# A change to a kernel

A Trainium2 kernel in Tile for eight cores. Each change is traced through the code before it is run; then its result is given, and at the end why.

## The inputs

From the reference program:

~~~python
D_MODEL = 1024
BATCH = 1
SEQ = 1024
DEPTH = 1
N_HEADS = 8
HEAD_DIM = 64
N_KV_HEADS = 2
GROUP = N_HEADS // N_KV_HEADS
ATTN_WIDTH = N_HEADS * HEAD_DIM
KV_WIDTH = 2 * N_KV_HEADS * HEAD_DIM
N_NSA_BRANCHES = 3
CMP_BLOCK = 32
CMP_STRIDE = 16
CMP_HIDDEN = 64
SEL_BLOCK = 64
SEL_TOP_N = 16
WINDOW = 512
Q_BLOCK = 128
POOL_GROUPS = 4
POOL_GROUP_DIM = 128
POOL_WIDTH = POOL_GROUPS * POOL_GROUP_DIM
POOL_WINDOWS = (2, 4, 8, 16)
N_MIXERS = 2
D_FF = 4 * D_MODEL
IN_WIDTH = ATTN_WIDTH + N_NSA_BRANCHES * KV_WIDTH + N_NSA_BRANCHES * N_HEADS + POOL_WIDTH + N_MIXERS * D_MODEL
EPS = 1e-6
NEG = -1e30
FORCE = 1e6
kernel_name = "nsa_pool_gated_hybrid"
_drawn_inputs = setup_float32
def setup_float32(seed: int = 0) -> dict:
    key = jax.random.key(0)
    ks = jax.random.split(key, 16)
    def nrm(k, shape, fan_in):
        return jax.random.normal(k, shape, jnp.float32) * (fan_in ** -0.5)
    def gain(k, shape):
        return 1.0 + 0.02 * jax.random.normal(k, shape, jnp.float32)
    return {
        "x": jax.random.normal(ks[0], (BATCH, SEQ, D_MODEL), jnp.float32),
        "norm1_g": gain(ks[1], (DEPTH, D_MODEL)),
        "w_in": nrm(ks[2], (DEPTH, D_MODEL, IN_WIDTH), D_MODEL),
        "cmp_pe": 0.02 * jax.random.normal(ks[3], (DEPTH, 2, CMP_BLOCK, HEAD_DIM), jnp.float32),
        "cmp_w1": nrm(ks[4], (DEPTH, 2, CMP_BLOCK, HEAD_DIM, CMP_HIDDEN), CMP_BLOCK * HEAD_DIM),
        "cmp_w2": nrm(ks[5], (DEPTH, 2, CMP_HIDDEN, HEAD_DIM), CMP_HIDDEN),
        "w_attn_proj": nrm(ks[6], (DEPTH, ATTN_WIDTH, D_MODEL), ATTN_WIDTH),
        "w_pool": nrm(ks[7], (DEPTH, POOL_GROUPS, POOL_GROUP_DIM, POOL_GROUP_DIM), POOL_GROUP_DIM),
        "pool_scale": gain(ks[8], (DEPTH, POOL_WIDTH)),
        "w_pool_proj": nrm(ks[9], (DEPTH, POOL_WIDTH, D_MODEL), POOL_WIDTH),
        "w_out": nrm(ks[10], (DEPTH, D_MODEL, D_MODEL), D_MODEL),
        "norm2_g": gain(ks[11], (DEPTH, D_MODEL)),
        "w_ff1": nrm(ks[12], (DEPTH, D_MODEL, D_FF), D_MODEL),
        "w_ff2": nrm(ks[13], (DEPTH, D_FF, D_MODEL), D_FF),
        "final_g": gain(ks[14], (D_MODEL,)),
    }
def setup_float32(seed=0):
    import zlib
    import numpy as np
    out = dict(_drawn_inputs(seed))
    spreads = {}
    factors = {'norm1_g': 4.742,
     'cmp_pe': 200.0,
     'pool_scale': 18.338,
     'norm2_g': 13.312,
     'final_g': 23.653}
    for name, (base, spread) in spreads.items():
        noise = np.random.default_rng([zlib.crc32(name.encode()), seed]).standard_normal(out[name].shape)
        drawn = base * np.exp(spread * noise) if base else spread * noise
        out[name] = __import__('jax').numpy.asarray(drawn.astype(out[name].dtype))
    for name, factor in factors.items():
        out[name] = (out[name] * factor).astype(out[name].dtype)
    return out
def setup_inputs():
    return {k: jnp.asarray(v).astype(jnp.bfloat16) for k, v in setup_float32(0).items()}
~~~

## The kernel

This version passes the check below. Parts that the changes do not touch are left out, as marked.

~~~python
from concourse import mybir
import concourse.bass as bass
from concourse.kernels.custom_comms.operand import DstId, remote_transfer
from concourse.libnrt import (
    TRN2_NUM_CORES_PER_NODE as NODE,
    PhysicalAddress,
    get_dma_mask_from_physical,
    logical_to_physical_core_id,
)
BF = mybir.dt.bfloat16
F32 = mybir.dt.float32
ALU = mybir.AluOpType
ACT = mybir.ActivationFunctionType
AX = mybir.AxisListType
ALL = [list(range(8))]
NEGM = -1e30
def input_shard_spec():
    return {"x": (None, ("core_a", "core_b", "hbm"), None)}
def kernel(tc, ins, outs):
    nc = tc.nc
    x_d = ins["x"][0]
    w_in_d = ins["w_in"][0].rearrange("(ko p) c -> p ko c", p=128)
    out_d = outs[0][0]
    from contextlib import ExitStack
    with ExitStack() as es:
        sb = es.enter_context(tc.sbuf_pool(name="sb", bufs=1))
        wp = es.enter_context(tc.sbuf_pool(name="wp", bufs=5))
# ... lines 28 to 30 left out
        pf = es.enter_context(tc.psum_pool(name="pf", bufs=1))
        e1s = es.enter_context(ExitStack())
        e1 = e1s.enter_context(tc.sbuf_pool(name="e1", bufs=1))
        def big():
            return pb.tile([128, 1024], F32, name="big")
        def mm1(dt=F32):
            if dt == BF:
                return pm.tile([128, 1024], BF, name="mm1")
            return pm.tile([128, 512], F32, name="mm1")
        def one(pool, name, dt=F32):
            return pool.tile([128, 1024 if dt == BF else 512], dt, name=name)
        chain = []
        gate = []
        def sync_dep(inst, on, why):
            tc.add_manual_dep(inst.ins, on.ins.name,
                              mybir.DependencyInfo(mybir.DependencyClass.Sync, mybir.DependencyReason.DATA),
                              reason=why)
        def load(out, in_, depth=4):
            i = nc.sync.dma_start(out=out, in_=in_)
            if len(chain) >= depth:
                sync_dep(i, chain[-depth], "load pacing")
            if gate:
                sync_dep(i, gate.pop(), "exchange first")
            chain.append(i)
            return i
# ... lines 56 to 59 left out
        zeros = sb.tile([128, 512], BF, name="zeros")
        nc.vector.memset(zeros[:], 0.0)
        warm = sb.tile([128, 1], F32, name="warm")
        nc.scalar.activation(warm[:], zeros[:, 0:1], ACT.Tanh)
        x_sb = sb.tile([128, 1024], BF, name="x_sb")
        nc.sync.dma_start(out=x_sb[:], in_=x_d)
        gv = sb.tile([20, 128], BF, name="gv")
        nc.sync.dma_start(out=gv[0:8, :], in_=ins["norm1_g"][0].rearrange("(a b) -> a b", b=128))
        wa = e1.tile([128, 8, 1304], BF, name="wa")
# ... lines 69 to 72 left out
        pe_sb = sb.tile([32, 2, 64], BF, name="pe_sb")
        nc.sync.dma_start(out=pe_sb[:], in_=ins["cmp_pe"][0].rearrange("b l d -> l b d"))
        wpi = sb.tile([128, 8, 512], BF, name="wpi")
        w1 = sb.tile([128, 32, 64], BF, name="w1")
        w2 = sb.tile([128, 64], BF, name="w2")
        w1v = ins["cmp_w1"][0].rearrange("b l d h -> b d l h")
        def keep_warm(n):
            t = one(pf, "fill")
            for _ in range(n):
                nc.tensor.matmul(t[:, 0:512], lhsT=zeros[:, 0:128], rhs=zeros[:], start=True, stop=True)
        keep_warm(4)
        ident = sb.tile([128, 128], BF, name="ident")
        ones = sb.tile([128, 128], BF, name="ones")
        mhalf = sb.tile([128, 1], F32, name="mhalf")
        ii = e1.tile([128, 8, 2], F32, name="ii")
        aug = e1.tile([128, 3, 8, 64], BF, name="aug")
        QKt = sb.tile([128, 8, 400], BF, name="QKt")
        QK = QKt[:, :, 0:384].rearrange("p r (a b) -> p r a b", a=3)
        KC = sb.tile([128, 64], BF, name="KC")
        Tsend = e1.tile([64, 8, 400], BF, name="Tsend")
        Ts = Tsend[:, :, 0:384].rearrange("p r (a b) -> p r a b", a=3)
        Csend = e1.tile([128, 8, 128], BF, name="Csend")
        Nsend = e1.tile([128, 8, 134], BF, name="Nsend")
        C = sb.tile([128, 8, 128], BF, name="C")
        N = sb.tile([128, 8, 134], BF, name="N")
# ... lines 98 to 103 left out
        nc.gpsimd.affine_select(out=ident[:], in_=ones[:], pattern=[[-1, 128]], compare_op=ALU.is_equal,
                                fill=0.0, base=0, channel_multiplier=1)
# ... lines 106 to 119 left out
        def aug_T(k):
            t = one(po, "ops", BF) if k == 2 else mm1(BF)
            tv = t[:].rearrange("p (a b) -> p a b", a=8)
            for j in range(8):
                nc.tensor.transpose(tv[64:128, j, :], aug[:, k, j, :], ident[:])
            augT.append(tv)
        aug_T(0)
        aug_T(1)
        gT = sb.tile([128, 20], F32, name="gT")
        sq = e1.tile([128, 1024], BF, name="sq_junk")
        ss = e1.tile([128, 2], F32, name="ss_n1")
# ... lines 131 to 133 left out
        rs1 = e1.tile([128, 1], F32, name="rs_n1")
# ... lines 135 to 138 left out
        xs = e1.tile([128, 1024], BF, name="xs_n1")
        nc.vector.tensor_scalar(xs[:], x_sb[:], rs1[:], None, op0=ALU.mult)
        hT = sb.tile([128, 8, 128], BF, name="hT_n1")
        tg = one(po, "ops", BF)
        nc.tensor.transpose(tg[:, 0:8], gv[0:8, :], ident[0:8, 0:8])
        ta = pb.tile([128, 2048], BF, name="big")[:, 0:640].rearrange("p (a b) -> p a b", a=5)
# ... lines 145 to 154 left out
        tri = sb.tile([128, 128], BF, name="tri")
        nc.gpsimd.affine_select(out=tri[:], in_=zeros[:, 0:128], pattern=[[-1, 128]], compare_op=ALU.is_ge,
                                fill=NEGM, base=0, channel_multiplier=1)
        edg = sb.tile([128, 128], BF, name="edg")
        nc.gpsimd.affine_select(out=edg[:], in_=zeros[:, 0:128], pattern=[[1, 128]], compare_op=ALU.is_gt,
                                fill=NEGM, base=0, channel_multiplier=-1)
        dsel = sb.tile([128, 8], BF, name="dsel")
# ... lines 162 to 165 left out
        nc.gpsimd.affine_select(out=KC[64:128, :], in_=ones[64:128, 0:64], pattern=[[-1, 64]], compare_op=ALU.is_equal,
                                fill=0.0, base=-1, channel_multiplier=1)
        nc.gpsimd.iota(KC[64:65, :], pattern=[[16, 64]], base=32, channel_multiplier=0,
                       allow_small_or_imprecise_dtypes=True)
        nc.gpsimd.memset(KC[64:65, 63:64], NEGM)
        QC = sb.tile([128, 1024], BF, name="QC")
        for b in range(2):
            nc.gpsimd.affine_select(out=QC[64:128, b * 512:(b + 1) * 512], in_=zeros[64:128, :], pattern=[[1, 512]],
                                    compare_op=ALU.is_ge, fill=NEGM, base=512 * b - 15, channel_multiplier=-16)
        nc.gpsimd.memset(QC[64:65, :], 1.0)
        VC = sb.tile([128, 65], BF, name="VC")
        nc.gpsimd.memset(VC[:, 64:65], 1.0)
        mx = [sb.tile([128, 2, 8], F32, name=f"mx{i}") for i in range(4)]
        for i in range(4):
            nc.gpsimd.memset(mx[i][:], 0.0)
        def proj_T(t, n, cols):
            for k in range(8):
                nc.tensor.matmul(t[:, n * 128:(n + 1) * 128], lhsT=cols(k), rhs=hT[:, k, :],
                                 start=(k == 0), stop=(k == 7))
            return t[:, n * 128:(n + 1) * 128]
        def put(g, out, in_):
            return (nc.scalar.copy if g else nc.vector.tensor_copy)(out, in_)
        def cols(c):
            return lambda k: wa[:, k, c:c + 128]
        gth = e1.tile([128, 24], F32, name="gth")
        def proj_V(br):
            t = one(po, "ops") if br else one(pf, "fill")
            c, n = ((896, 128), (1152, 152))[br]
            for k in range(8):
                nc.tensor.matmul(t[:, 0:n], lhsT=hT[:, k, :], rhs=wa[:, k, c:c + n], start=(k == 0), stop=(k == 7))
            if br:
                nc.scalar.activation(gth[:], t[:, 128:152], ACT.Tanh, scale=0.5)
            for g in range(2):
                put(br and not g, Nsend[:, 4 * g:4 * g + 4, br * 65:br * 65 + 64],
                    t[:, g * 64:(g + 1) * 64].unsqueeze(1).to_broadcast([128, 4, 64]))
        Kc = e1.tile([64, 2, 2, 128], BF, name="Kc")
        for br in range(2):
# ... lines 203 to 205 left out
        for g in range(2):
            nc.vector.tensor_copy(Ts[:, 4 * g:4 * g + 4, 1:3, :],
                                  Kc[:, g, :, :].unsqueeze(1).to_broadcast([64, 4, 2, 128]))
        for a in range(2):
            t = big()
# ... lines 211 to 214 left out
            for z in range(2):
                dst = Ts[:, 4 * a + z:4 * a + 4:2, 0, :]
                if z:
                    lastT = nc.scalar.activation(dst, tv[z * 64:z * 64 + 64], ACT.Copy, scale=0.125)
                else:
                    nc.vector.tensor_scalar(dst, tv[z * 64:z * 64 + 64], 0.125, None, op0=ALU.mult)
        proj_V(0)
        Cc = e1.tile([128, 2, 128], BF, name="Cc")
# ... lines 223 to 226 left out
        for g in range(2):
            lastC = nc.vector.tensor_copy(Csend[:, 4 * g:4 * g + 4, :], Cc[:, g, :].unsqueeze(1).to_broadcast([128, 4, 128]))
        proj_V(1)
        keep_warm(6)
        lastN = nc.vector.tensor_scalar(Nsend[:, :, 130:133], gth[:].rearrange("p (h b) -> p h b", b=3), 0.5, 0.5,
                                        op0=ALU.mult, op1=ALU.add)
        with tc.collective(replica_groups=ALL, shared_outs=[QKt[0:64], C[:], N[:]], sems=3) as cc:
            pat = "R p S f -> S p R f"
            cc.remote_dma_broadcast_einops(QKt[0:64], Tsend[:], remote_sem=cc.sems[2], rearrange=pat)
            cc.remote_dma_broadcast_einops(C[:], Csend[:], remote_sem=cc.sems[0], rearrange=pat)
            cc.remote_dma_broadcast_einops(N[:], Nsend[:], remote_sem=cc.sems[1], rearrange=pat)
            cc.wait_inc(cc.sems[2], 16, acquire=[QKt[0:64]])
            cc.wait_inc(cc.sems[0], 16, acquire=[C[:]])
            cc.wait_inc(cc.sems[1], 16, acquire=[N[:]])
        gate.append(lastC)
        load(w1[0:64, :, :], w1v[0], depth=9)
        gate.append(lastN)
        load(w1[64:128, :, :], w1v[1], depth=9)
        load(w2[:], ins["cmp_w2"][0].rearrange("b h e -> (b h) e"), depth=9)
        for q in range(2):
            load(wpi[:, q * 4:q * 4 + 4, :], w_in_d[:, q * 4:q * 4 + 4, 1304:1816], depth=3)
        u = sb.tile([128, 512], BF, name="u")
        uall = sb.tile([128, 8, 64], BF, name="uall")
        us = sb.tile([128, 8, 64], BF, name="us")
        uh = sb.tile([128, 64], BF, name="uh")
        def u_proj():
            t = one(pf, "fill")
            for h in range(2):
                for k in range(h * 4, h * 4 + 4):
                    nc.tensor.matmul(t[:], lhsT=hT[:, k, :], rhs=wpi[:, k, :], start=(k == 0), stop=(k == 7))
                yield
            nc.scalar.copy(u[:], t[:])
            yield
            t = one(pf, "fill")
            for g in range(4):
                nc.tensor.matmul(t[:, g * 16:(g + 1) * 16], lhsT=u[:, g * 128:(g + 1) * 128], rhs=bhs[:, g, :],
                                 start=True, stop=True)
            nc.scalar.copy(uh[:], t[:, 0:64])
            with tc.collective(replica_groups=ALL, shared_outs=[uall[:]], sems=1) as cc:
                cc.remote_dma_broadcast_einops(uall[:], uh[:], remote_sem=cc.sems[0], repeat="R p f -> S p R f")
                cc.wait_inc(cc.sems[0], 16, acquire=[uall[:]])
        WIN = (2, 4, 8, 16)
        rec = sb.tile([128, 16], BF, name="rec")
        for c in range(16):
            nc.gpsimd.memset(rec[:, c:c + 1], 1.0 / (c + 1))
        bms = sb.tile([128, 4, 128], BF, name="bms")
        bm0 = sb.tile([128, 4, 16], BF, name="bm0")
        bhs = sb.tile([128, 4, 16], BF, name="bhs")
        nc.gpsimd.memset(bhs[:], 0.0)
        for g, w in enumerate(WIN):
            nc.gpsimd.memset(bhs[96:128, g, :], 1.0 / w)
            nc.gpsimd.affine_select(out=bhs[96:128, g, :], in_=bhs[96:128, g, :], pattern=[[-1, 16]],
                                    compare_op=ALU.is_ge, fill=0.0, base=w - 1 - 32, channel_multiplier=1)
        two = sb.tile([128, 128], BF, name="two")
        nc.gpsimd.tensor_scalar(two[:], ident[:], 2.0, None, op0=ALU.mult)
        def bands():
            for g, w in enumerate(WIN):
                nc.gpsimd.memset(bms[:, g, :], 1.0 / w)
                nc.gpsimd.memset(bm0[:, g, :], 1.0 / w)
                nc.gpsimd.tensor_copy(bm0[:, g, 0:w], rec[:, 0:w])
                for b_, n in ((bms, 128), (bm0, 16)):
                    nc.gpsimd.affine_select(out=b_[:, g, :], in_=b_[:, g, :], pattern=[[1, n]],
                                            compare_op=ALU.is_ge, fill=0.0, base=0, channel_multiplier=-1)
                    nc.gpsimd.affine_select(out=b_[:, g, :], in_=b_[:, g, :], pattern=[[-1, n]],
                                            compare_op=ALU.is_ge, fill=0.0, base=w - 1, channel_multiplier=1)
                    nc.gpsimd.tensor_tensor(b_[:, g, :], b_[:, g, :], ident[:, 0:n], op=ALU.subtract)
            nc.gpsimd.tensor_tensor(bm0[:], bm0[:], bms[:, :, 0:16], op=ALU.subtract)
        self_ = sb.tile([128, 9], F32, name="self_")
        def select():
            for b in range(2):
                nc.vector.tensor_copy(self_[b * 64:b * 64 + 64, :], QKt[0:64, 0, 385:394])
            nc.vector.scalar_tensor_tensor(bms[:, :, 0:16], bm0[:], self_[:, 8:9], bms[:, :, 0:16], op0=ALU.mult,
                                           op1=ALU.add)
            nc.vector.tensor_tensor(us[:], uall[:], self_[:, 0:8].unsqueeze(2).to_broadcast([128, 8, 64]), op=ALU.mult)
        wpl = sb.tile([128, 4, 128], BF, name="wpl")
        wpp = sb.tile([128, 4, 1024], BF, name="wpp")
        wap = sb.tile([128, 4, 1024], BF, name="wap")
        wmg = []
        for m in (1, 0):
            w = wp.tile([128, 8, 1024], BF, name="wbig")
            for q in range(8):
                c = 1816 + m * 1024 + (q // 2) * 256
                k = q % 2 * 4
                load(w[:, k:k + 4, (q // 2) * 256:(q // 2 + 1) * 256], w_in_d[:, k:k + 4, c:c + 256])
            wmg.append(w)
            if m:
                load(wpl[:], ins["w_pool"][0].rearrange("g c d -> c g d"))
                for q in range(4):
                    load(wpp[:, q:q + 1, :],
                         ins["w_pool_proj"][0].rearrange("(g c) d -> c g d", c=128)[:, q:q + 1, :])
        for q in range(4):
            load(wap[:, q:q + 1, :], ins["w_attn_proj"][0].rearrange("(g c) d -> c g d", c=128)[:, q:q + 1, :])
        def load_big(src_fn, name="wbig"):
            w = wp.tile([128, 8, 1024], BF, name=name)
            for q in range(8):
                load(w[:, q:q + 1, :], src_fn(q))
            return w
        wo = load_big(lambda q: ins["w_out"][0].rearrange("(ko p) c -> p ko c", p=128)[:, q:q + 1, :])
# ... lines 325 to 327 left out
        fg = sb.tile([128, 1024], BF, name="fg")
        load(fg[:], ins["final_g"][:].unsqueeze(0).to_broadcast([128, 1024]))
        wf2 = [wp.tile([128, 8, 1024], BF, name="wbig") for _ in range(4)]
        PC = ((0, 512), (512, 768), (768, 1024))
        for c0, c1 in PC:
            n = 1024 // (c1 - c0)
            for m in range(4):
                for q in range(8 // n):
                    load(wf2[m][:, q * n:(q + 1) * n, c0:c1], f2v[:, m * 8 + q * n:m * 8 + (q + 1) * n, c0:c1])
        e1s.close()
        e2s = es.enter_context(ExitStack())
        e2 = e2s.enter_context(tc.sbuf_pool(name="e2", bufs=1, reuse_waits="tile"))
        Cf = C[:].rearrange("p r t -> p (r t)")
        hg = e2.tile([128, 64], BF, name="hg")
        nc.vector.memset(hg[:, 63:64], 0.0)
        peb = sb.tile([128, 1], F32, name="peb")
        def compress():
            t = mm1()
            for b in range(2):
                p = slice(b * 64, b * 64 + 64)
                for l in range(32):
                    nc.tensor.matmul(t[p, 64:65], lhsT=w1[p, l, :], rhs=peT[p, l:l + 1], start=(l == 0), stop=(l == 31))
            nc.scalar.copy(peb[:], t[:, 64:65])
            yield
            t = mm1()
            for l in range(32):
                for b in range(2):
                    p = slice(b * 64, b * 64 + 64)
                    nc.tensor.matmul(t[p, 0:63], lhsT=w1[p, l, :], rhs=Cf[p, l:l + 993:16], start=(l == 0),
                                     stop=(l == 31))
            hx = e2.tile([128, 64], F32, name="hx")
            nc.scalar.activation(hx[:, 0:63], t[:, 0:63], ACT.Identity, bias=peb[:])
            yield
            h2_ = e2.tile([128, 64], F32, name="h2_")
            nc.vector.tensor_tensor(h2_[:, 0:63], hx[:, 0:63], hx[:, 0:63], op=ALU.mult)
            nc.vector.tensor_scalar(h2_[:, 0:63], h2_[:, 0:63], 0.044715, 1.0, op0=ALU.mult, op1=ALU.add)
            nc.vector.tensor_tensor(h2_[:, 0:63], h2_[:, 0:63], hx[:, 0:63], op=ALU.mult)
            nc.scalar.activation(h2_[:, 0:63], h2_[:, 0:63], ACT.Tanh, scale=0.7978845608028654)
            yield
            nc.vector.scalar_tensor_tensor(hg[:, 0:63], h2_[:, 0:63], 1.0, hx[:, 0:63], op0=ALU.add, op1=ALU.mult)
            yield
            t = mm1()
            nc.tensor.matmul(t[0:64, 0:64], lhsT=w2[0:64, :], rhs=hg[0:64, :], start=True, stop=True)
            t2 = mm1()
            for z in range(2):
                nc.tensor.matmul(t2[z * 64:z * 64 + 64, 64:128], lhsT=hg[64:128, :], rhs=w2[64:128, :], start=True,
                                 stop=True)
            nc.scalar.activation(KC[0:64, :], t[0:64, 0:64], ACT.Copy, scale=0.5)
            nc.scalar.activation(VC[:, 0:64], t2[:, 64:128], ACT.Copy, scale=0.5)
            yield
        slope = sb.tile([128, 1], F32, name="slope")
        nc.vector.tensor_copy(slope[64:68, :], QKt[0:4, 0, 384:385])
        nc.vector.tensor_scalar(QK[64:68, :, 0, :], QK[64:68, :, 0, :], slope[64:68, :], None, op0=ALU.mult)
        KR = 128
        def q_cmp():
            nc.vector.tensor_copy(QC[0:64, :].rearrange("p (a b) -> p a b", a=8), QK[0:64, :, 0, :])
            nc.vector.tensor_scalar(QC[64:65, :], QC[64:65, :], slope[64:65, :], None, op0=ALU.mult)
        o_all = sb.tile([128, 8, 64], BF, name="o_all")
        ocw = e2.tile([128, 8, 64], F32, name="ocw")
        def cmp_attn():
            S = big()
            for i in range(8):
                nc.tensor.matmul(S[:, i * 64:(i + 1) * 64], lhsT=QC[:, i * 128:(i + 1) * 128], rhs=KC[:], start=True,
                                 stop=True)
            Sv = S[:, 0:512].rearrange("p (a b) -> p a b", a=8)
            mc = e2.tile([128, 8], F32, name="mc")
            nc.vector.tensor_reduce(mc[:], Sv, axis=AX.X, op=ALU.max)
            nc.vector.tensor_scalar(mc[:], mc[:], -1e20, None, op0=ALU.max)
            sc = e2.tile([128, 8, 64], F32, name="sc")
            nc.vector.tensor_tensor(sc[:], Sv, mc[:].unsqueeze(2).to_broadcast([128, 8, 64]), op=ALU.subtract)
            Pc = e2.tile([128, 512], BF, name="Pc")
            nc.scalar.activation(Pc[:], sc[:].rearrange("p a b -> p (a b)"), ACT.Exp)
            yield
            yield
            t = mm1(BF)
            for a in range(4):
                nc.tensor.transpose(t[:, a * 128:(a + 1) * 128], Pc[:, a * 128:(a + 1) * 128], ident[:])
            PcT = e2.tile([128, 4, 128], BF, name="PcT")
            nc.scalar.copy(PcT[:].rearrange("p a b -> p (a b)"), t[:, 0:512])
            yield
            ob = [big()[:, 0:512].rearrange("p (a b) -> p a b", a=4) for _ in range(2)]
            for i in range(8):
                z = i % 2
                nc.tensor.matmul(ob[z][:, i // 2, 0:65], lhsT=PcT[z * 64:z * 64 + 64, i // 2, :],
                                 rhs=VC[z * 64:z * 64 + 64, :], start=True, stop=True)
            rc = e2.tile([128, 8], F32, name="rc")
            for z in range(2):
                nc.vector.tensor_scalar(rc[:, z::2], ob[z][:, :, 64], 1e-30, None, op0=ALU.max)
            nc.vector.reciprocal(rc[:], rc[:])
            nc.vector.tensor_tensor(rc[:], rc[:], N[:, :, 130], op=ALU.mult)
            for z in range(2):
                nc.vector.tensor_tensor(ocw[:, z::2, :], ob[z][:, :, 0:64],
                                        rc[:, z::2].unsqueeze(2).to_broadcast([128, 4, 64]), op=ALU.mult)
        def max_pass(hf):
            for jj in range(2):
                i = hf * 2 + jj
                for br in range(2):
                    k0 = 0 if br == 0 else max(0, i - 4)
                    S = big()
                    n = i + 1 - k0
                    for c0 in range(0, n, 4):
                        cn = min(4, n - c0)
                        last = c0 + cn == n
                        edge = br == 1 and c0 == 0 and i >= 4
                        nc.tensor.matmul(S[:, c0 * 128:(c0 + cn) * 128], lhsT=QK[0:KR, i, 0, :],
                                         rhs=QK[0:KR, k0 + c0:k0 + c0 + cn, 1 + br, :], start=True,
                                         stop=not (last or edge))
                        if last:
                            nc.tensor.matmul(S[:, (n - 1) * 128:n * 128], lhsT=ident[:], rhs=tri[:], start=False,
                                             stop=not edge)
                        if edge:
                            nc.tensor.matmul(S[:, 0:128], lhsT=ident[:], rhs=edg[:], start=False, stop=True)
                    nc.vector.tensor_reduce(mx[hf][:, br, i:i + 1], S[:, 0:n * 128], axis=AX.X, op=ALU.max)
                    yield
            nm = sb.tile([128, 16], BF, name=f"nm{hf}")
            nc.vector.tensor_scalar(nm[:], mx[hf][:].rearrange("p a b -> p (a b)"), -1e20, -1.0, op0=ALU.max,
                                    op1=ALU.mult)
            t = mm1(BF)
            nc.tensor.transpose(t[96:112, 0:128], nm[:], ident[:], tile_position=(0, 96))
            nc.vector.tensor_tensor(
                QK[96:112, hf * 2:hf * 2 + 2, 0, :],
                t[96:112, 0:128].unsqueeze(1).to_broadcast([16, 2, 128]),
                dsel[96:112, hf * 2:hf * 2 + 2].unsqueeze(2).to_broadcast([16, 2, 128]), op=ALU.mult)
            yield
        wsum = []
        last_pv = [None]
        def exp_pass(hf):
            q_lo = hf * 2
            got = []
            for br in range(2):
                segs = []
                for kt in range(0, q_lo + 2):
                    a = max(kt, q_lo)
                    b = q_lo + 1 if br == 0 else min(q_lo + 1, kt + 4)
                    if a <= b:
                        segs.append((kt, a, b + 1))
                banks = []
                for s in sorted(segs, key=lambda s: s[1] - s[2]):
                    for bk in banks:
                        if sum(z[2] - z[1] for z in bk) + s[2] - s[1] <= 4:
                            bk.append(s)
                            break
                    else:
                        banks.append([s])
                P = e2.tile([128, len(banks) * 512], BF, name=f"P{hf}{br}")
                where = {}
                for b0, bk in enumerate(banks):
                    S = mm1()
                    off = 0
                    for kt, a, b in bk:
                        n = (b - a) * 128
                        diag = a == kt
                        edge = br == 1 and b - 1 == kt + 4
                        nc.tensor.matmul(S[:, off:off + n], lhsT=QK[0:KR, kt, 1 + br, :],
                                         rhs=QK[0:KR, a:b, 0, :], start=True, stop=not (diag or edge))
                        if diag:
                            nc.tensor.matmul(S[:, off:off + 128], lhsT=tri[:], rhs=ident[:], start=False,
                                             stop=not edge)
                        if edge:
                            nc.tensor.matmul(S[:, off + n - 128:off + n], lhsT=edg[:], rhs=ident[:], start=False,
                                             stop=True)
                        for i in range(a, b):
                            o = b0 * 512 + off + (i - a) * 128
                            where[(kt, i)] = P[:, o:o + 128]
                        off += n
                    nc.scalar.activation(P[:, b0 * 512:b0 * 512 + off], S[:, 0:off], ACT.Exp)
                    yield
                got.append(where)
            ops = one(po, "ops")
            ov = ops[:, 0:260].rearrange("p (a b c) -> p a b c", a=2, b=2)
            for z in range(2):
                i = q_lo + z
                for br in range(2):
                    kts = sorted(kt for (kt, ii_) in got[br] if ii_ == i)
                    for n_, kt in enumerate(kts):
                        pv = nc.tensor.matmul(ov[:, z, br, :], lhsT=got[br][(kt, i)],
                                              rhs=N[:, kt, br * 65:br * 65 + 65], start=(n_ == 0),
                                              stop=(n_ == len(kts) - 1))
            rl = e2.tile([128, 2, 2], F32, name=f"rl{hf}")
            nc.vector.reciprocal(rl[:], ov[:, :, :, 64])
            nc.vector.tensor_tensor(rl[:], rl[:], N[:, q_lo:q_lo + 2, 131:133], op=ALU.mult)
            wt = e2.tile([128, 2, 2, 64], F32, name=f"wt{hf}")
            nc.vector.tensor_tensor(wt[:], ov[:, :, :, 0:64], rl[:].unsqueeze(3).to_broadcast([128, 2, 2, 64]),
                                    op=ALU.mult)
            nc.vector.tensor_tensor(wt[:, :, 0, :], wt[:, :, 0, :], wt[:, :, 1, :], op=ALU.add)
            wsum.append((q_lo, wt))
            last_pv[0] = pv
        def flush(eng=nc.vector):
            while wsum:
                q_lo, wt = wsum.pop(0)
                eng.tensor_tensor(o_all[:, q_lo:q_lo + 2, :], wt[:, :, 0, :], ocw[:, q_lo:q_lo + 2, :],
                                        op=ALU.add)
        th = sb.tile([128, 2, 8, 128], BF, name="th")
        late_fill = [lambda: one(pf, "fill")]
        def merge_gate(m, c4):
            t = late_fill[0]()
            for c in range(4):
                for k in range(8):
                    nc.tensor.matmul(t[:, c * 128:(c + 1) * 128],
                                     lhsT=wmg[1 - m][:, k, (c4 * 4 + c) * 128:(c4 * 4 + c + 1) * 128],
                                     rhs=hT[:, k, :], start=(k == 0), stop=(k == 7))
                yield
            nc.scalar.activation(th[:, m, c4 * 4:c4 * 4 + 4, :].rearrange("p a b -> p (a b)"), t[:, 0:512], ACT.Tanh,
                                 scale=0.5)
        bb = sb.tile([128, 8, 128], BF, name="bb")
        def pool_branch():
            select()
            t = late_fill[0]()
            for g in range(4):
                nc.tensor.matmul(t[:, g * 128:(g + 1) * 128], lhsT=u[:, g * 128:(g + 1) * 128], rhs=bms[:, g, :],
                                 start=True, stop=True)
            halo = one(pf, "fill")
            for R in range(8):
                nc.tensor.matmul(halo[:, 0:64], lhsT=ident[:], rhs=us[:, R, :], start=(R == 0), stop=(R == 7))
            hs = sb.tile([128, 4, 16], F32, name="hs")
            nc.scalar.copy(hs[:].rearrange("p a b -> p (a b)"), halo[:, 0:64])
            yield
            pT = sb.tile([128, 4, 128], BF, name="pT")
            tv = t[:, 0:512].rearrange("p (a b) -> p a b", a=4)
            nc.scalar.copy(pT[:, :, 16:128], tv[:, :, 16:128])
            nc.vector.tensor_tensor(pT[:, :, 0:16], tv[:, :, 0:16], hs[:], op=ALU.add)
            t = late_fill[0]()
            for g in range(4):
                nc.tensor.matmul(t[:, g * 128:(g + 1) * 128], lhsT=wpl[:, g, :], rhs=pT[:, g, :], start=True, stop=True)
            yield
            yp = sb.tile([128, 4, 128], BF, name="yp")
            nc.vector.tensor_tensor(yp[:], t[:, 0:512].rearrange("p (a b) -> p a b", a=4),
                                    gT[:, 16:20].unsqueeze(2).to_broadcast([128, 4, 128]), op=ALU.mult)
            for q in range(2):
                t = late_fill[0]()
                for c in range(4):
                    for g in range(4):
                        nc.tensor.matmul(t[:, c * 128:(c + 1) * 128], lhsT=wpp[:, g, (q * 4 + c) * 128:(q * 4 + c + 1) * 128],
                                         rhs=yp[:, g, :], start=(g == 0), stop=(g == 3))
                yield
                nc.vector.scalar_tensor_tensor(bb[:, q * 4:q * 4 + 4, :], th[:, 1, q * 4:q * 4 + 4, :], 1.0,
                                               t[:, 0:512].rearrange("p (a b) -> p a b", a=4), op0=ALU.add, op1=ALU.mult)
        def run(*streams):
            streams = [iter(x) for x in streams]
            while streams:
                for x in list(streams):
                    if next(x, run) is run:
                        streams.remove(x)
        def weave(*streams):
            nxt = sorted(((i + 0.5) / n * (1 - lo) + lo + 1e-4 * k, k) for k, (x, n, lo) in enumerate(streams) for i in range(n))
            for _, k in nxt:
                next(streams[k][0], None)
        def some(x, n):
            for _ in range(n):
                if next(x, run) is run:
                    return
                yield
        def late(n, x):
            for _ in range(n):
                yield
            yield from x
        def fillers():
            yield from merge_gate(1, 0)
            yield from merge_gate(1, 1)
            yield from pool_branch()
            yield from merge_gate(0, 0)
            yield from merge_gate(0, 1)
        fill = fillers()
        m = [max_pass(q) for q in range(4)]
        e = [exp_pass(q) for q in range(4)]
        def heated(x):
            for _ in x:
                keep_warm(1)
                yield
        run(heated(some(m[0], 4)))
        run(heated(some(m[1], 1)))
        keep_warm(1)
        run(m[0])
        run(heated(some(m[1], 1)))
        t = one(pf, "fill", BF)
        nc.tensor.transpose(t[:, 0:20], gv[:], ident[0:20, 0:20])
        nc.scalar.copy(gT[:, 8:20], t[:, 8:20])
        peT = sb.tile([128, 32], BF, name="peT")
        t = one(pf, "fill", BF)
        nc.tensor.transpose(t[:, 0:32], pe_sb[:].rearrange("l b d -> l (b d)"), ident[0:32, 0:32])
        nc.scalar.copy(peT[:], t[:, 0:32])
        weave((heated(m[1]), 4, 0), (e[0], 4, 0))
        q_cmp()
        c_in, c_at, u_in = compress(), cmp_attn(), u_proj()
        weave((m[2], 6, 0), (e[1], 6, 0), (c_in, 6, 0), (u_in, 4, 0.1))
        bands()
        weave((m[3], 6, 0), (e[2], 8, 0), (c_at, 4, 0), (fill, 5, 0.2))
        flush()
        late_fill[0] = big
        weave((e[3], 9, 0), (fill, 9, 0))
        flush()
        om = sb.tile([128, 8, 64], BF, name="om")
        with tc.collective(replica_groups=ALL, shared_outs=[om[:]], sems=1) as cc:
            cc.remote_dma_broadcast_einops(om[:], o_all[:], remote_sem=cc.sems[0], rearrange="R p S f -> S p R f")
            cc.wait_inc(cc.sems[0], 16, acquire=[om[:]])
        e2s.close()
        lt = es.enter_context(tc.sbuf_pool(name="lt", bufs=1, reuse_waits="tile"))
        late_fill[0] = mm1
        run(fill)
        order.close()
        oT = lt.tile([128, 4, 128], BF, name="oT")
# ... lines 629 to 631 left out
        for g in range(4):
            nc.tensor.transpose(tv[:, g, :], omf[:, g * 128:(g + 1) * 128], ident[:])
        nc.vector.tensor_copy(oT[:], tv)
        yT = lt.tile([128, 8, 128], BF, name="yT")
        for q in range(2):
# ... lines 637 to 642 left out
            ya = lt.tile([128, 4, 128], BF, name=f"ya{q}")
            nc.vector.scalar_tensor_tensor(ya[:], th[:, 0, q * 4:q * 4 + 4, :], 1.0, tv, op0=ALU.add, op1=ALU.mult)
            nc.vector.tensor_tensor(yT[:, q * 4:q * 4 + 4, :], ya[:], bb[:, q * 4:q * 4 + 4, :], op=ALU.add)
        pc = ((0, 512), (512, 768), (768, 1024))
        xp = [one(po, "ops"), one(pf, "fill"), big()]
        for p, (c0, c1) in zip(xp, pc):
            nc.tensor.matmul(p[:, 0:c1 - c0], lhsT=two[:], rhs=x_sb[:, c0:c1], start=True, stop=False)
        for kh in range(2):
            for p, (c0, c1) in zip(xp, pc):
                for k in range(kh * 4, kh * 4 + 4):
                    nc.tensor.matmul(p[:, 0:c1 - c0], lhsT=yT[:, k, :], rhs=wo[:, k, c0:c1], start=False, stop=(k == 7))
        x2 = lt.tile([128, 1024], F32, name="x2")
        x2b = lt.tile([128, 1024], BF, name="x2b")
        for n, (p, (c0, c1)) in enumerate(zip(xp, pc)):
            if n == 1:
                nc.scalar.activation(x2b[:, c0:c1], p[:, 0:c1 - c0], ACT.Copy, scale=0.5)
            else:
                nc.vector.tensor_scalar(x2b[:, c0:c1], p[:, 0:c1 - c0], 0.5, None, op0=ALU.mult)
        h2T = lt.tile([128, 8, 128], BF, name="h2T")
        ta = mm1(BF)[:, 0:512].rearrange("p (a b) -> p a b", a=4)
        tb = [mm1(BF)[:, 0:256].rearrange("p (a b) -> p a b", a=2),
              pb.tile([128, 2048], BF, name="big")[:, 0:256].rearrange("p (a b) -> p a b", a=2)]
        for k in range(8):
            nc.tensor.transpose(ta[:, k, :] if k < 4 else tb[k // 2 - 2][:, k % 2, :], x2b[:, k * 128:(k + 1) * 128],
                                ident[:])
        nc.vector.tensor_tensor(h2T[:, 0:4, :], ta, gT[:, 8:12].unsqueeze(2).to_broadcast([128, 4, 128]), op=ALU.mult)
        for k in (4, 5):
            nc.scalar.activation(h2T[:, k, :], tb[0][:, k - 4, :], ACT.Copy, scale=gT[:, 8 + k:9 + k])
        nc.vector.tensor_tensor(h2T[:, 6:8, :], tb[1], gT[:, 14:16].unsqueeze(2).to_broadcast([128, 2, 128]),
                                op=ALU.mult)
        for p, (c0, c1) in zip(xp, pc):
            nc.scalar.activation(x2[:, c0:c1], p[:, 0:c1 - c0], ACT.Copy, scale=0.5)
        def sumsq(src, n, out, eng):
            sq = lt.tile([128, 512], BF, name="sqj")
            if eng is nc.scalar:
                nc.scalar.activation(sq[:, 0:n], src, ACT.Square, scale=1.0 / 32, accum_out=out)
            else:
                nc.vector.scalar_tensor_tensor(sq[:, 0:n], src, 1.0 / 1024, src, op0=ALU.mult, op1=ALU.mult,
                                               accum_out=out)
        ss2 = lt.tile([128, 2], F32, name="ss2")
        r2 = lt.tile([128, 1], F32, name="r2")
        for q in range(2):
            sumsq(x2[:, q * 512:(q + 1) * 512], 512, ss2[:, q:q + 1], nc.vector)
        nc.vector.tensor_scalar(r2[:], ss2[:, 0:1], ss2[:, 1:2], 1e-6, op0=ALU.add, op1=ALU.add)
        nc.vector.reciprocal(r2[:], r2[:])
        fT = lt.tile([128, 32, 128], BF, name="fT")
        for j4 in range(8):
# ... lines 690 to 697 left out
            fr = lt.tile([128, 512], BF, name=f"fr{j4 % 2}")
# ... lines 699 to 705 left out
        x3 = lt.tile([128, 1024], F32, name="x3")
        ss3 = lt.tile([128, 4], F32, name="ss3")
        xg = [lt.tile([128, c1 - c0], BF, name=f"xg{c0}") for c0, c1 in PC]
        ssum = lt.tile([128, 1], F32, name="ssum")
# ... lines 710 to 726 left out
        ev = lt.tile([128, 8, 1024], BF, name="ev")
        evs = lt.tile([128, 8], F32, name="evs")
# ... lines 729 to 731 left out
        with tc.collective(replica_groups=ALL, shared_outs=[ev[:], evs[:]], sems=3) as cc:
            for arm in tc.SwitchCoreId([mybir.EngineType.Pool], n=NODE if nodes[0] == nodes[1] else 4 * NODE):
# ... lines 734 to 739 left out
                    def to0(h, src, dst):
                        return remote_transfer(dst_ids=[DstId(rid=pa.rid, pnc=pa.pnc)], dma_engine_mask=masks[r],
                                               remote_sem=cc.sems[h].sem, src=src, dst=dst)
# ... lines 743 to 745 left out
                else:
                    n = sum(bin(m).count("1") for m in masks[1:])
                    cc.wait_entry_barrier(synchronizes=[ev[:], evs[:]])
                    for h, (c0, c1) in enumerate(PC):
                        cc.wait_inc(cc.sems[h], n * (2 if h == 2 else 1),
                                    acquire=[ev[:, 1:8, c0:c1]] + ([evs[:, 1:8]] if h == 2 else []))
        outr = out_d.rearrange("(r p) f -> p r f", r=8)
        ob = wp.tile([128, 8, 1024], BF, name="wbig")
# ... lines 754 to 760 left out
~~~

## The check

Each version is built for the chip and then run in the instruction-level simulator with its race detector on. The run must end, and the outputs must be finite and agree with the reference within bounds. A version can fail by a data race, a semaphore race, a deadlock, NaN or inf, wrong values, a read of memory that it has not written, or a refusal by the build. The simulator fills memory that was never written with NaN and refuses most reads of bytes that still belong to an earlier tile. Tile gives a tile its slot at its first write; tiles of one tag take their slots in the order in which the code first writes them, while other ready work may be reordered; a deadlock over slots is found when the kernel is built.

## Change 1, to the kernel above

~~~diff
--- before.py
+++ after.py
@@ -239,22 +239,22 @@
             cc.wait_inc(cc.sems[0], 16, acquire=[C[:]])
             cc.wait_inc(cc.sems[1], 16, acquire=[N[:]])
         gate.append(lastC)
-        load(w1[0:64, :, :], w1v[0], depth=9)
+        for q in range(2):
+            load(wpi[:, q * 4:q * 4 + 4, :], w_in_d[:, q * 4:q * 4 + 4, 1304:1816], depth=9)
         gate.append(lastN)
-        load(w1[64:128, :, :], w1v[1], depth=9)
+        for b in range(2):
+            load(w1[b * 64:b * 64 + 64, :, :], w1v[b], depth=9)
         load(w2[:], ins["cmp_w2"][0].rearrange("b h e -> (b h) e"), depth=9)
-        for q in range(2):
-            load(wpi[:, q * 4:q * 4 + 4, :], w_in_d[:, q * 4:q * 4 + 4, 1304:1816], depth=3)
         u = sb.tile([128, 512], BF, name="u")
         uall = sb.tile([128, 8, 64], BF, name="uall")
         us = sb.tile([128, 8, 64], BF, name="us")
         uh = sb.tile([128, 64], BF, name="uh")
         def u_proj():
             t = one(pf, "fill")
-            for h in range(2):
-                for k in range(h * 4, h * 4 + 4):
-                    nc.tensor.matmul(t[:], lhsT=hT[:, k, :], rhs=wpi[:, k, :], start=(k == 0), stop=(k == 7))
-                yield
+            for k in range(8):
+                nc.tensor.matmul(t[:], lhsT=hT[:, k, :], rhs=wpi[:, k, :], start=(k == 0), stop=(k == 7))
+                if k % 2:
+                    yield
             nc.scalar.copy(u[:], t[:])
             yield
             t = one(pf, "fill")
@@ -266,37 +266,37 @@
                 cc.remote_dma_broadcast_einops(uall[:], uh[:], remote_sem=cc.sems[0], repeat="R p f -> S p R f")
                 cc.wait_inc(cc.sems[0], 16, acquire=[uall[:]])
         WIN = (2, 4, 8, 16)
-        rec = sb.tile([128, 16], BF, name="rec")
+        rec = sb.tile([128, 16], F32, name="rec")
         for c in range(16):
             nc.gpsimd.memset(rec[:, c:c + 1], 1.0 / (c + 1))
-        bms = sb.tile([128, 4, 128], BF, name="bms")
-        bm0 = sb.tile([128, 4, 16], BF, name="bm0")
         bhs = sb.tile([128, 4, 16], BF, name="bhs")
         nc.gpsimd.memset(bhs[:], 0.0)
         for g, w in enumerate(WIN):
             nc.gpsimd.memset(bhs[96:128, g, :], 1.0 / w)
             nc.gpsimd.affine_select(out=bhs[96:128, g, :], in_=bhs[96:128, g, :], pattern=[[-1, 16]],
                                     compare_op=ALU.is_ge, fill=0.0, base=w - 1 - 32, channel_multiplier=1)
+        bms = sb.tile([128, 4, 128], BF, name="bms")
+        for g, w in enumerate(WIN):
+            nc.gpsimd.memset(bms[:, g, :], 1.0 / w)
+            nc.gpsimd.affine_select(out=bms[:, g, :], in_=bms[:, g, :], pattern=[[-1, 128]],
+                                    compare_op=ALU.is_ge, fill=0.0, base=w - 1, channel_multiplier=1)
+        nc.gpsimd.affine_select(out=bms[:], in_=bms[:], pattern=[[0, 4], [1, 128]], compare_op=ALU.is_ge, fill=0.0,
+                                base=0, channel_multiplier=-1)
         two = sb.tile([128, 128], BF, name="two")
         nc.gpsimd.tensor_scalar(two[:], ident[:], 2.0, None, op0=ALU.mult)
-        def bands():
-            for g, w in enumerate(WIN):
-                nc.gpsimd.memset(bms[:, g, :], 1.0 / w)
-                nc.gpsimd.memset(bm0[:, g, :], 1.0 / w)
-                nc.gpsimd.tensor_copy(bm0[:, g, 0:w], rec[:, 0:w])
-                for b_, n in ((bms, 128), (bm0, 16)):
-                    nc.gpsimd.affine_select(out=b_[:, g, :], in_=b_[:, g, :], pattern=[[1, n]],
-                                            compare_op=ALU.is_ge, fill=0.0, base=0, channel_multiplier=-1)
-                    nc.gpsimd.affine_select(out=b_[:, g, :], in_=b_[:, g, :], pattern=[[-1, n]],
-                                            compare_op=ALU.is_ge, fill=0.0, base=w - 1, channel_multiplier=1)
-                    nc.gpsimd.tensor_tensor(b_[:, g, :], b_[:, g, :], ident[:, 0:n], op=ALU.subtract)
-            nc.gpsimd.tensor_tensor(bm0[:], bm0[:], bms[:, :, 0:16], op=ALU.subtract)
+        rat = sb.tile([128, 4, 16], F32, name="rat")
+        nc.gpsimd.memset(rat[:], 0.0)
         self_ = sb.tile([128, 9], F32, name="self_")
         def select():
             for b in range(2):
                 nc.vector.tensor_copy(self_[b * 64:b * 64 + 64, :], QKt[0:64, 0, 385:394])
-            nc.vector.scalar_tensor_tensor(bms[:, :, 0:16], bm0[:], self_[:, 8:9], bms[:, :, 0:16], op0=ALU.mult,
-                                           op1=ALU.add)
+            for g, w in enumerate(WIN):
+                nc.vector.tensor_scalar(rat[:, g, 0:w], rec[:, 0:w], float(w), -1.0, op0=ALU.mult, op1=ALU.add)
+            nc.vector.tensor_scalar(rat[:], rat[:], self_[:, 8:9], 1.0, op0=ALU.mult, op1=ALU.add)
+            nc.vector.tensor_tensor(bms[:, :, 0:16], bms[:, :, 0:16], rat[:], op=ALU.mult)
+            nc.vector.tensor_tensor(bms[:], bms[:], ident[:].unsqueeze(1).to_broadcast([128, 4, 128]),
+                                    op=ALU.subtract)
+        def halo_sel():
             nc.vector.tensor_tensor(us[:], uall[:], self_[:, 0:8].unsqueeze(2).to_broadcast([128, 8, 64]), op=ALU.mult)
         wpl = sb.tile([128, 4, 128], BF, name="wpl")
         wpp = sb.tile([128, 4, 1024], BF, name="wpp")
@@ -531,7 +531,7 @@
                                  scale=0.5)
         bb = sb.tile([128, 8, 128], BF, name="bb")
         def pool_branch():
-            select()
+            halo_sel()
             t = late_fill[0]()
             for g in range(4):
                 nc.tensor.matmul(t[:, g * 128:(g + 1) * 128], lhsT=u[:, g * 128:(g + 1) * 128], rhs=bms[:, g, :],
@@ -569,7 +569,8 @@
                     if next(x, run) is run:
                         streams.remove(x)
         def weave(*streams):
-            nxt = sorted(((i + 0.5) / n * (1 - lo) + lo + 1e-4 * k, k) for k, (x, n, lo) in enumerate(streams) for i in range(n))
+            nxt = sorted((lo + (i + 0.5) / n * (hi - lo) + 1e-4 * k, k)
+                         for k, (x, n, lo, hi) in enumerate([(*s_, 1)[:4] for s_ in streams]) for i in range(n))
             for _, k in nxt:
                 next(streams[k][0], None)
         def some(x, n):
@@ -598,7 +599,7 @@
         run(heated(some(m[1], 1)))
         keep_warm(1)
         run(m[0])
-        run(heated(some(m[1], 1)))
+        run(some(m[1], 1))
         t = one(pf, "fill", BF)
         nc.tensor.transpose(t[:, 0:20], gv[:], ident[0:20, 0:20])
         nc.scalar.copy(gT[:, 8:20], t[:, 8:20])
@@ -606,15 +607,15 @@
         t = one(pf, "fill", BF)
         nc.tensor.transpose(t[:, 0:32], pe_sb[:].rearrange("l b d -> l (b d)"), ident[0:32, 0:32])
         nc.scalar.copy(peT[:], t[:, 0:32])
-        weave((heated(m[1]), 4, 0), (e[0], 4, 0))
+        c_in, c_at, u_in = compress(), cmp_attn(), u_proj()
+        weave((m[1], 4, 0), (e[0], 4, 0), (u_in, 4, 0))
         q_cmp()
-        c_in, c_at, u_in = compress(), cmp_attn(), u_proj()
-        weave((m[2], 6, 0), (e[1], 6, 0), (c_in, 6, 0), (u_in, 4, 0.1))
-        bands()
-        weave((m[3], 6, 0), (e[2], 8, 0), (c_at, 4, 0), (fill, 5, 0.2))
+        select()
+        weave((m[2], 6, 0), (e[1], 6, 0), (u_in, 2, 0, 0.4), (c_in, 6, 0.1), (fill, 3, 0.5))
+        weave((m[3], 6, 0), (e[2], 8, 0), (c_at, 4, 0), (fill, 5, 0))
         flush()
         late_fill[0] = big
-        weave((e[3], 9, 0), (fill, 9, 0))
+        weave((e[3], 9, 0), (fill, 8, 0))
         flush()
         om = sb.tile([128, 8, 64], BF, name="om")
         with tc.collective(replica_groups=ALL, shared_outs=[om[:]], sems=1) as cc:
~~~

### Trace

1. Hunks, in order.
   - Loads: `wpi` (two DMAs) moves ahead of `w1` and `w2`. Gate `lastC` now sits on the first `wpi` load and `lastN` on the first `w1` load; `wpi` depth goes from 3 to 9.
   - `u_proj`: one yield per two k instead of one per four; `pf` tag "fill".
   - Constants: `rec` becomes F32, `bm0` goes, `bms` is built at setup on Pool, `rat` [128,4,16] F32 is new.
   - `select` rescales `bms`; `halo_sel` takes over the write of `us`.
   - `pool_branch` calls `halo_sel`.
   - `weave` gains an upper bound `hi`.
   - Schedule: one `heated` is dropped from a `run`; weave 1 loses its heating and gains `u_in`; weave 2 gains `fill`; `bands()` goes; the counts of `fill` change.

2. Loads. Could a gate form a cycle? The first `wpi` load pops `lastC`, a Vector copy into `Csend`. `lastN` needs `gth`, which needs `proj_V(1)`, which reads `wa` and `hT`. Neither reads `wpi`, `w1` or `w2`. Each `gate.pop()` meets exactly one entry, since the first load after each append takes it and later loads find the list empty. `chain[-9]` is always an earlier load, so pacing points backwards only. No cycle.

3. `u_proj` by count. Yields fall after k=1, 3, 5, 7, then after `nc.scalar.copy(u[:], t[:])`. That is five yields; a sixth `next` runs the halo matmuls, `uh` and the collective. Weave 1 gives four, leaving the generator stopped after k=7 with `t` unread; weave 2 gives two. Total six, so `u` and `uall` are both written.

4. Does anything take "fill" while that accumulator is open? `pf` has `bufs=1`, so a second "fill" tile written between k=0 and the copy would wait for a release traced later. In weave 1 the streams are `m[1]` (tags "big" and "mm1"), `e[0]` ("mm1", "ops") and `u_in`. `keep_warm` is the only "fill" user that `heated` adds, and `heated` is no longer around `m[1]`. The transposes of `gv` and `pe_sb` take "fill" before the weave, and each is followed by its `nc.scalar.copy`. `q_cmp()` and `select()` allocate no PSUM.

5. Weave 2 needs the numbers. `(*s_, 1)[:4]` turns a triple into hi=1 and leaves the quadruple intact. `u_in` with n=2, lo=0, hi=0.4 runs near 0.1 and 0.3. `fill` with n=3, lo=0.5 runs near 0.583, 0.75, 0.917. So `merge_gate(1, 0)` asks for "fill" only after `u_in` has copied both of its tiles out. The line that closes it is `(u_in, 2, 0, 0.4)` against `(fill, 3, 0.5)`.

6. Accumulation over the yields: k=0 has `start`, k=7 has `stop`, and the tile is a whole 2 KiB bank. The Trainium skill says a starting matmul clears the written-bits of its bank and quadrants only. The interleaved matmuls go to other tiles, in other banks, so the partial sum survives.

7. Remaining streams.
   - `m[1]` has five yields; two are used beforehand, and four more `next` calls finish it.
   - `m[2]` has five yields and gets six calls.
   - `e[0]`: segments of 2 and 1 blocks make one bank per branch, two yields, four calls.
   - `e[1]`: two banks per branch, four yields, six calls.
   - `compress` has five yields and gets six calls, so `KC` and `VC` are ready for `cmp_attn` in weave 3.
   - `peT` is assigned before the first call of `c_in`, and `q_cmp()` still precedes `cmp_attn`.

8. `fill`: yields are 4 + 4 + 4 + 4 + 4.
   - Weave 2 takes 3, weave 3 takes 5. Eight in all stop inside `merge_gate(1, 1)` after its last matmuls, before its tanh. Both tiles come from "fill", and the first tanh is traced before the second allocation.
   - Weave 4 starts with that tanh, then `pool_branch`, whose `t` is "big" and whose `halo` is "fill", already free.
   - After 16 calls `merge_gate(0, 0)` holds one "big" tile; `run(fill)` reads it before any later "big" request. Between them, only the `om` exchange and pool changes are printed.

9. Is "big" oversubscribed in weave 3? `fill` does not reach "big" there; `late_fill[0] = big` comes afterwards. `cmp_attn` and `m[3]` use it as before. In weave 4 `e[3]` uses "mm1" and "ops", so `fill` alone uses "big", each tile read before the next needs more than one other.

10. Values in `bms`. The first select keeps `p - j + w - 1 >= 0`; the second, with pattern `[[0, 4], [1, 128]]`, keeps `j - p >= 0` for all four groups. The result is 1/w for 0 <= j-p < w. For column c below w, `rat` is `(w/(c+1) - 1)*self8 + 1`; for others 0*self8 + 1 = 1. With self8=1 the product is 1/(c+1), with 0 it stays 1/w. For w=2, c=0: 0.5*2 = 1. Column 1: 0.5*1. For w=16, c=15: 1. Subtracting `ident` over all 128 columns gives the old matrix to bf16 rounding. The selector's content is written in left-out lines; its column 8 already had the same role in the old blend.

11. Was `ident` subtracted twice or before the scaling? `select` is called once, and subtraction is its last line, after the multiply. Scaling the diagonal before subtraction gives 1/(c+1) - 1, as `bm0` had it.

12. Legality and first writes. `rat` is fully memset on Pool before Vector writes `[:, g, 0:w]`, at most 16 columns. `rec` gets all sixteen memsets. The Vector multiply mixes BF and F32 in SBUF with equal start partitions; the skill describes integer and narrower inputs converted to fp32 internally. Pool touches SBUF only. The pointer scalar `self_[:, 8:9]` is F32, written by the two copies at the top of `select`, from `QKt` after its acquire. Tile tracks Pool-to-Vector and Vector-to-TensorE dependences on these named tiles.

13. `us` moves to `halo_sel`: first called in weave 4, after `uall` was acquired in weave 2 and after `self_` was written. `bhs` is set before `u_proj` is first stepped. No name `bm0` or `bands` remains in use. `bms` is read only in `pool_branch`, after `select`.

14. The `uall` exchange keeps its place between the first exchange and `om`; its one semaphore and wait of 16 are unchanged. Removing `bands` takes Pool work that followed it and removes no explicit wait. Earlier merge matmuls wait for `wmg[0]` loads, which depend on no later matmul for their slots, being the first "wbig" tile.

15. Space: `rec` grows 32 bytes, `rat` adds 256, `bm0` gives back 128; the net is 160 bytes per partition, too small to sum.

16. Weighing: no fault was found. The riskiest access is the "fill" accumulator held across weave 1 and into weave 2, closed by the unheated `m[1]` and by `u_in` ending near 0.3 before `fill` starts near 0.58. The remaining doubt is the left-out lines and the two-dimensional select pattern. The forecast is a pass.

Verdict before the run: it passes the check (chance of passing: 88 in 100).

### Result

The version passed the check.

## Why change 1 passed

A near version deadlocked:

~~~text
concourse.bass_interp.DeadlockException: Deadlock detected!
Tile fill_916 (needed by I-917, InstMatmult from kernel.py::262) is waiting for a slot of tag 'fill' (without tag= or offset=, a tile's tag is its name) of pool 'pf' (bufs=1); all of that tag's slots are held by fill_880.
Tile wbig_519 (needed by I-520, InstDMACopy from kernel.py::49) is waiting for a slot of tag 'wbig' (without tag= or offset=, a tile's tag is its name) of pool 'wp' (bufs=5); all of that tag's slots are held by wbig_465, wbig_479, wbig_492, wbig_501, wbig_510.
If the tiles on a line above must be live at the same time, raise bufs= for their tag or give some of them another tag.
[cut]
~~~

From that version to this one (the hunks that bear on the fault; 3 others are left out):

~~~diff
--- before.py
+++ after.py
@@ -574,5 +570,6 @@
                         streams.remove(x)
         def weave(*streams):
-            nxt = sorted(((i + 0.5) / n * (1 - lo) + lo + 1e-4 * k, k) for k, (x, n, lo) in enumerate(streams) for i in range(n))
+            nxt = sorted((lo + (i + 0.5) / n * (hi - lo) + 1e-4 * k, k)
+                         for k, (x, n, lo, hi) in enumerate([(*s_, 1)[:4] for s_ in streams]) for i in range(n))
             for _, k in nxt:
                 next(streams[k][0], None)
@@ -615,6 +612,6 @@
         q_cmp()
         select()
-        weave((m[2], 6, 0), (e[1], 6, 0), (u_in, 2, 0), (c_in, 6, 0.1), (fill, 3, 0.5))
-        weave((m[3], 6, 0), (e[2], 8, 0), (c_at, 4, 0), (fill, 7, 0))
+        weave((m[2], 6, 0), (e[1], 6, 0), (u_in, 2, 0, 0.4), (c_in, 6, 0.1), (fill, 3, 0.5))
+        weave((m[3], 6, 0), (e[2], 8, 0), (c_at, 4, 0), (fill, 5, 0))
         flush()
         late_fill[0] = big
~~~

Pool `pf` has `bufs=1`, and a "fill" tile is released only after its last access, write or read, in code order. The narrowest place is the second weave, where `u_in` and `fill` both use "fill". With `(u_in, 2, 0, 0.4)`, its two steps run near 0.1 and 0.3. The copy into `u` and the halo matmuls with their copy into `uh` are therefore traced before `merge_gate(1, 0)` opens its tile near 0.583.

The near version had `(u_in, 2, 0)`, which puts the steps near 0.25 and 0.75. At 0.583 the merge tile opens, and it is read only by the tanh after four yields. At 0.75 `u_proj` asks for its second tile. Counting from the hunk headers, line 262 is that halo matmul both before and after change 1, so fill_916 is its tile. By the times above, the only "fill" tile still open there is the merge tile, which makes it fill_880. The wbig line likely follows, because the stuck gate still reads `wmg[0]`.

The slot rule comes from the code, the stated check and the message. The cut from 7 to 5 `fill` steps also matters: the ninth call starts `pool_branch`, whose `t` and `halo` would both be "fill" while `late_fill[0]` still gives "fill". That fault alone was not run. With 5, the ninth call comes after `late_fill[0] = big`.

On a chip. No chip run of this version is shown, and a pass in the simulator leaves that open.

The trace in hindsight. The forecast was right. Step 5 decided it, with the times 0.1, 0.3 and 0.583, and steps 3, 4 and 8 supply the rest.

False: step 13, "`bms` is read only in `pool_branch`"; `select` reads it in its multiply and its subtraction, and the setup selects read it too. False: step 8, "only the `om` exchange and pool changes are printed"; `flush()` stands there as well. Neither false statement affects the outcome.

Step 8 did not say that `pool_branch` needs `late_fill[0] = big` to keep `t` and `halo` apart. The pass settles, for the simulator, the doubts about left-out lines and the two-dimensional select pattern in step 16.

To carry over. When generators that hold a tile across yields share a one-slot tag, compute the interleaving times and check that each holder's last read is traced before the other's first write. Count the calls too, so that a generator needing two tiles at once starts only after its tag has been switched.
